# A change to a kernel

A Trainium2 kernel in raw Bass for eight cores. Each change is traced through the code before it is run; then its result is given, and at the end why.

## The inputs

From the reference program:

~~~python
D_MODEL = 1024
BATCH = 8
SEQ = 2048
DEPTH = 1
MIX_WIDTH = D_MODEL
CONV_WIDTH = D_MODEL // 2
ATTN_WIDTH = MIX_WIDTH - CONV_WIDTH
N_DIFF_HEADS = 4
DIFF_HEAD_DIM = ATTN_WIDTH // (2 * N_DIFF_HEADS)
DIFF_V_DIM = 2 * DIFF_HEAD_DIM
CONV_KERNEL = 31
CONV_PAD = (CONV_KERNEL - 1) // 2
ROPE_THETA = 10000.0
Q_BLOCK = 128
EPS = 1e-6
LN_EPS = 1e-5
IN_COLS = 3 * CONV_WIDTH + 4 * ATTN_WIDTH
def setup_inputs(seed: int = 0) -> dict:
    key = jax.random.key(seed)
    ks = jax.random.split(key, 18)
    f32 = jnp.float32
    nrm = lambda k, shape, sc: jax.random.normal(k, shape, f32) * sc
    return {
        "x": nrm(ks[0], (BATCH, SEQ, D_MODEL), 1.0),
        "norm_g": 1.0 + nrm(ks[1], (DEPTH, D_MODEL), 0.02),
        "w_in": nrm(ks[2], (DEPTH, D_MODEL, IN_COLS), D_MODEL ** -0.5),
        "conv_w": nrm(ks[3], (DEPTH, CONV_KERNEL, CONV_WIDTH), CONV_KERNEL ** -0.5),
        "conv_b": nrm(ks[4], (DEPTH, CONV_WIDTH), 0.02),
        "conv_ln_g": 1.0 + nrm(ks[5], (DEPTH, CONV_WIDTH), 0.02),
        "conv_ln_b": nrm(ks[6], (DEPTH, CONV_WIDTH), 0.02),
        "w_pw": nrm(ks[7], (DEPTH, CONV_WIDTH, CONV_WIDTH), CONV_WIDTH ** -0.5),
        "b_pw": nrm(ks[8], (DEPTH, CONV_WIDTH), 0.02),
        "lambda_q1": nrm(ks[9], (DEPTH, DIFF_HEAD_DIM), 0.1),
        "lambda_k1": nrm(ks[10], (DEPTH, DIFF_HEAD_DIM), 0.1),
        "lambda_q2": nrm(ks[11], (DEPTH, DIFF_HEAD_DIM), 0.1),
        "lambda_k2": nrm(ks[12], (DEPTH, DIFF_HEAD_DIM), 0.1),
        "head_norm_g": 1.0 + nrm(ks[13], (DEPTH, DIFF_V_DIM), 0.02),
        "w_out": nrm(ks[14], (DEPTH, MIX_WIDTH, D_MODEL), MIX_WIDTH ** -0.5),
        "final_norm_g": 1.0 + nrm(ks[15], (D_MODEL,), 0.02),
    }
~~~

## The kernel

This version passes the check below.

~~~python
import numpy as np
import ml_dtypes
import concourse.bass as bass
import concourse.mybir as mybir
from concourse.bass_utils import run_bass_kernel_spmd
F32 = mybir.dt.float32
BF16 = mybir.dt.bfloat16
ALU = mybir.AluOpType
AF = mybir.ActivationFunctionType
AX = mybir.AxisListType
S = 2048
D = 1024
C = 512
NT = S // 128
NCORES = 8
KW = 31
NPH = 4
TAU = S // NPH
NGR = C // 32
NBL = 9
HALO = 4
EPS = 1e-6
LN_EPS = 1e-5
LAM_INIT = 0.2
VW = 130
NP = NT // 2
NG_ITERS = 32 * NP
def build():
    nc = bass.Bass("TRN2", target_bir_lowering=False)
    def din(name, shape, dt=F32):
        return nc.dram_tensor(name, shape, dt, kind="ExternalInput").ap()
    x = din("x", [S, D])
    w_in = din("w_in", [7, 128, 4096])
    w_pw = din("w_pw", [C, C])
    lq1 = din("lq1", [1, 64])
    lk1 = din("lk1", [1, 64])
    lq2 = din("lq2", [1, 64])
    lk2 = din("lk2", [1, 64])
    w_out = din("w_out", [128, 8192])
    fin_g = din("fin_g", [1, D])
    cols = din("cols", [128, 64])
    taps = din("taps", [128, NGR * NBL * NPH])
    c_identb = din("c_identb", [128, 128], BF16)
    c_rot = din("c_rot", [128, 128], BF16)
    c_phase = din("c_phase", [128, 128], BF16)
    c_half = din("c_half", [128, 32])
    c_cos = din("c_cos", [128, S])
    c_sin = din("c_sin", [128, S])
    out = nc.dram_tensor("out", [S, D], F32, kind="ExternalOutput").ap()
    off = [16512]
    def sb(name, shape, dt, at=None):
        nbytes = int(np.prod(shape[1:])) * (2 if dt == BF16 else 4)
        if at is None:
            at = off[0]
            off[0] += (nbytes + 63) // 64 * 64
        return nc.alloc_sbuf_tensor_at(name, shape, dt, offset=at), at
    identb, _ = sb("identb", [128, 128], BF16)
    rotm, _ = sb("rotm", [128, 128], BF16)
    phm, _ = sb("phm", [128, 128], BF16)
    half, _ = sb("half", [128, 32], F32)
    colv, _ = sb("colv", [128, 64], F32)
    wtab, _ = sb("wtab", [128, NGR, NBL * NPH], F32)
    lam4, _ = sb("lam4", [128, 4, 64], F32)
    small, _ = sb("small", [128, 256], F32)
    hT, hT_at = sb("hT", [128, 8, S], BF16)
    wsl, W_at = sb("wsl", [128, 3, 8, 512], BF16)
    sga, sga_at = sb("sga", [128, 4, S], BF16)
    QT, QT_at = sb("QT", [128, 4, S], BF16)
    KT, KT_at = sb("KT", [128, 4, S], BF16)
    u2, u2_at = sb("u2", [128, NGR, TAU + 2 * HALO], BF16)
    Wc, Wc_at = sb("Wc", [128, 4, NBL, 128], BF16)
    Vg, V_at = sb("Vg", [128, NT, 4, VW], BF16)
    Gt, G_at = sb("Gt", [128, NT, 512], BF16)
    _, Z_at = sb("xs", [128, 4, D], F32)
    xnb, _ = sb("xnb", [128, 2, D], BF16)
    junk, _ = sb("junk", [128, D], BF16)
    thb, _ = sb("thb", [128, 2, 512], F32)
    qbb, _ = sb("qbb", [128, 2, 512], BF16)
    rt1, _ = sb("rt1", [128, 2, 512], F32)
    rt2, _ = sb("rt2", [128, 2, 512], F32)
    cb, cb_at = sb("cb", [128, 2, 512], BF16)
    csq, _ = sb("csq", [128, 2, 512], BF16)
    assert off[0] <= 229376, off[0]
    yT = hT
    xf_at = [base + 4096 * i for base in (Z_at, QT_at, KT_at, G_at) for i in range(4)]
    xf = [sb("xf%d" % t, [128, D], F32, at=xf_at[t])[0] for t in range(NT)]
    uT, _ = sb("uT", [128, 4, S], BF16, at=KT_at)
    cosT, _ = sb("cosT", [128, S], F32, at=Z_at)
    sinT, _ = sb("sinT", [128, S], F32, at=Z_at + 8192)
    cT, _ = sb("cT", [128, NGR, TAU], F32, at=Z_at)
    lnv, _ = sb("lnv", [128, 512], F32, at=Z_at + 32768)
    lnr, _ = sb("lnr", [128, 512], F32, at=Z_at + 34816)
    lnn, _ = sb("lnn", [128, 512], F32, at=cb_at)
    sT, _ = sb("sT", [128, NGR, TAU], BF16, at=u2_at)
    wpw, _ = sb("wpw", [128, NGR, 512], BF16, at=W_at + 8192)
    Eb, _ = sb("Eb", [128, 3, 2, 512], BF16, at=Z_at + 16384)
    at_t, _ = sb("at_t", [128, 2, 4, 128], F32, at=Z_at + 22528)
    at_o, _ = sb("at_o", [128, 2, 4, 128], F32, at=Z_at + 26624)
    yb, _ = sb("yb", [128, NT, 512], BF16, at=sga_at)
    wout, _ = sb("wout", [128, 8, D], BF16, at=W_at + 8192)
    rbuf, _ = sb("rbuf", [128, 3, D], F32, at=u2_at)
    fgB, _ = sb("fgB", [128, D], F32, at=u2_at + 12288)
    junk5, _ = sb("junk5", [128, D], BF16, at=Wc_at)
    PA = nc.alloc_psum_tensor("PA", [128, 4, 512], F32)
    PB = nc.alloc_psum_tensor("PB", [128, 4, 512], F32)
    PBb = PB[:].bitcast(BF16)
    pe, act, dve, pool, sp = nc.tensor, nc.scalar, nc.vector, nc.gpsimd, nc.sync
    sem = nc.alloc_semaphore
    d_c0, d_const, d_cs, d_u, d_wpw, d_wout, d_fg = [
        sem("d_" + n) for n in ("c0", "const", "cs", "u", "wpw", "wout", "fg")]
    d_x = [sem("d_x%d" % i) for i in range(NT)]
    d_w = [sem("d_w%d" % i) for i in range(3)]
    d_o = [sem("d_out%d" % i) for i in range(3)]
    s_xtp, s_pj, s_rot, s_cm, s_sm, s_pw, s_sc, s_pv, s_ybt, s_po = [
        sem("pe_" + n) for n in ("xtp", "proj", "rot", "conv", "stat", "pw", "score", "pv", "ybt", "po")]
    s_rms, s_lam, s_th, s_sga, s_qb, s_v, s_csq, s_g, s_la, s_sil, s_e, s_ybe, s_f = [
        sem("act_" + n) for n in ("rms", "lam", "tanh", "sga", "qb", "v", "csq", "gate", "lnstat", "silu", "exp",
                                  "ybe", "fin")]
    s_cst, s_xn, s_hT, s_u, s_t1, s_t2, s_wc, s_cv, s_lv, s_npd, s_ya, s_dr, s_red, s_res, s_out = [
        sem("dve_" + n) for n in ("const", "xn", "hT", "u", "t1", "t2", "wc", "conv", "lnstat", "norm", "ya", "drain",
                                  "red", "res", "out")]
    s_mem, s_rs, s_add, s_cb, s_npp, s_sq, s_hrs, s_tail = [
        sem("pool_" + n) for n in ("memset", "rs", "rope", "cb", "norm", "sq", "hrs", "tail")]
    SS1, RS1 = 0, 16
    LAMC = 40
    ZR = 48
    NZ = 64
    SSA = 72
    LNA = 80
    RSA = 88
    SS5, LN5, RS5 = 96, 112, 128
    HG = 150
    MS1, MHALF = 160, 176
    NG, CB, LG, LB, BP, HG0 = 0, 8, 24, 40, 56, 60
    xv = x.rearrange("(b p j) d -> j b p d", j=NPH, p=128)
    ov = out.rearrange("(b p j) d -> j b p d", j=NPH, p=128)
    SLAB_VALUE = [16, 16, 16, 32, 32, 32, 48]
    POOL_NORM = (3, 7, 11)
    neglam = small[:, LAMC + 5:LAMC + 6]
    def norm_wait(g):
        if g in POOL_NORM:
            return s_npp, 2 * POOL_NORM.index(g) + 2
        return s_npd, 2 * (g - sum(q < g for q in POOL_NORM)) + 2
    def prog_pe():
        pe.wait_ge(d_c0, 32)
        def transpose_x(t):
            b = t % 2
            pe.wait_ge(s_xn, t + 1)
            if t >= 2:
                pe.wait_ge(s_hT, t - 1)
            for dt in range(8):
                ins = pe.transpose(PBb[:, 2 + b, dt * 128:(dt + 1) * 128], xnb[:, b, dt * 128:(dt + 1) * 128],
                                   identb[:])
            ins.then_inc(s_xtp, 1)
        def wait_acc_free(g):
            g -= 4
            if g < 0:
                return
            if g < 16:
                pe.wait_ge(s_v, g + 1)
            elif g < 48:
                pe.wait_ge(s_u if g % 2 else s_th, g // 2 - 7)
            elif g < 64:
                pe.wait_ge(s_sga, g - 47)
            elif g < 96:
                pe.wait_ge(s_qb, g - 63)
                pe.wait_ge(s_t1, g - 63)
            else:
                pe.wait_ge(s_g, g - 95)
        def fm_group(g, slot, col, tc):
            wait_acc_free(g)
            for dt in range(8):
                ins = pe.matmul(PA[:, g % 4, :], lhsT=wsl[:, slot, dt, col * 128:(col + 1) * 128],
                                rhs=hT[:, dt, tc * 512:(tc + 1) * 512], start=(dt == 0), stop=(dt == 7))
            ins.then_inc(s_pj, 1)
        def tm_group(g, slot, tt):
            wait_acc_free(g)
            for dt in range(8):
                ins = pe.matmul(PA[:, g % 4, :], lhsT=hT[:, dt, tt * 128:(tt + 1) * 128],
                                rhs=wsl[:, slot, dt, :], start=(dt == 0), stop=(dt == 7))
            ins.then_inc(s_pj, 1)
        def rot(n):
            b = n % 2
            pe.wait_ge(s_qb, n + 1)
            if n >= 2:
                pe.wait_ge(s_t2, n - 1)
            pe.matmul(PB[:, b, :], lhsT=rotm[:], rhs=qbb[:, b, :], start=True, stop=True).then_inc(s_rot, 1)
        transpose_x(0)
        for t in range(NT):
            if t + 1 < NT:
                transpose_x(t + 1)
            pe.wait_ge(s_hT, t + 1)
            if t == 0:
                pe.wait_ge(d_w[0], SLAB_VALUE[0])
            tm_group(t, 0, t)
        for si in range(2):
            pe.wait_ge(d_w[1 + si], SLAB_VALUE[1 + si])
            for tc in range(4):
                for cl in range(2):
                    g = 16 + 16 * si + 4 * tc + 2 * cl
                    fm_group(g, 1 + si, cl, tc)
                    fm_group(g + 1, 1 + si, 2 + cl, tc)
        pe.wait_ge(d_w[0], SLAB_VALUE[3])
        for i in range(16):
            fm_group(48 + i, 0, i % 4, i // 4)
        pe.wait_ge(d_const, 16 * 8)
        for n in range(32):
            slot = 1 + n // 16
            if n % 16 == 0:
                pe.wait_ge(d_w[slot], SLAB_VALUE[4 + n // 16])
            fm_group(64 + n, slot, n % 4, n % 16 // 4)
            if n > 0:
                rot(n - 1)
        rot(31)
        def conv(g):
            if g < 2:
                pe.wait_ge(s_t2, 32)
            else:
                pe.wait_ge(s_cv, g - 1)
            pe.wait_ge(s_wc, g + 1)
            for b in range(NBL):
                ins = pe.matmul(PB[:, g % 2, :], lhsT=Wc[:, g % 4, b, :], rhs=u2[:, g, b:b + TAU], start=(b == 0),
                                stop=(b == NBL - 1))
            ins.then_inc(s_cm, 1)
        def stat(g):
            pe.wait_ge(s_cb, g + 1)
            pe.matmul(PB[:, 2, :], lhsT=phm[:], rhs=cb[:, g % 2, :], start=(g == 0), stop=(g == NGR - 1))
            pe.wait_ge(s_csq, g + 1)
            pe.matmul(PB[:, 3, :], lhsT=phm[:], rhs=csq[:, g % 2, :], start=(g == 0),
                      stop=(g == NGR - 1)).then_inc(s_sm, 1)
        pe.wait_ge(d_u, 16 * 32)
        pe.wait_ge(s_mem, 2)
        for g in range(NGR):
            conv(g)
            if g >= 2:
                stat(g - 2)
        stat(NGR - 2)
        stat(NGR - 1)
        pe.wait_ge(d_w[0], SLAB_VALUE[6])
        for tt in range(NT):
            tm_group(96 + tt, 0, tt)
        pe.wait_ge(d_wpw, 64)
        pe.wait_ge(s_g, 16)
        pe.wait_ge(s_lv, 2)
        for et in range(4):
            acc = PB if et % 2 else PA
            if et >= 2:
                pe.wait_ge(s_ya, 4 * (et - 1))
            for g in range(NGR):
                if et == 0:
                    pe.wait_ge(s_sil, g + 1)
                for j in range(NPH):
                    ins = pe.matmul(acc[:, j, :], lhsT=wpw[32 * j:32 * j + 32, g, et * 128:(et + 1) * 128],
                                    rhs=sT[32 * j:32 * j + 32, g, :], start=(g == 0), stop=(g == NGR - 1),
                                    tile_position=(32 * j, 0))
            ins.then_inc(s_pw, 1)
        def scores(g):
            r, p = g // NP, g % NP
            h, q8 = r // 8, r % 8
            if g >= 2:
                pe.wait_ge(s_e, g - 1)
            for kp in range(2):
                kt = 2 * p + kp
                for j in range(2):
                    ins = pe.matmul(PA[:, 2 * (g % 2) + j, kp * 256:(kp + 1) * 256],
                                    lhsT=KT[64 * j:64 * j + 64, h, kt * 128:(kt + 1) * 128],
                                    rhs=QT[64 * j:64 * j + 64, h, q8 * 256:(q8 + 1) * 256], start=True, stop=True,
                                    skip_group_check=True)
            ins.then_inc(s_sc, 1)
        def pv(g):
            r, p = g // NP, g % NP
            h, st = r // 8, r % 2
            if p == 0 and r >= 2:
                pe.wait_ge(s_dr, 5 * (r - 1))
            pe.wait_ge(s_e, g + 1)
            for kp in range(2):
                kt = 2 * p + kp
                for j in range(2):
                    for q2 in range(2):
                        ins = pe.matmul(PB[:, 2 * st + q2, j * 256:j * 256 + 129],
                                        lhsT=Eb[:, g % 3, j, kp * 256 + q2 * 128:kp * 256 + (q2 + 1) * 128],
                                        rhs=Vg[:, kt, h, 0:129], start=(kt == 0 and j == 0), stop=(kt == NT - 1),
                                        skip_group_check=True)
            ins.then_inc(s_pv, 1)
        pe.wait_ge(s_add, 32)
        pe.wait_ge(s_ya, 12)
        scores(0)
        scores(1)
        pe.wait_ge(s_ya, 16)
        for g in range(NG_ITERS):
            if g + 2 < NG_ITERS:
                scores(g + 2)
            pv(g)
        def yb_transpose(pi):
            b = pi % 2
            if pi >= 2:
                pe.wait_ge(s_ybe, pi - 1)
            for tl in range(2):
                for hh in range(4):
                    ins = pe.transpose(PBb[:, b, (tl * 4 + hh) * 128:(tl * 4 + hh + 1) * 128],
                                       yb[:, pi * 2 + tl, hh * 128:(hh + 1) * 128], identb[:])
            ins.then_inc(s_ybt, 1)
        def out_tile(t):
            a = t % 2
            pe.wait_ge(s_ybe, t // 2 + 1)
            if t < 2:
                pe.wait_ge(s_e, NG_ITERS)
            else:
                pe.wait_ge(s_res, t - 1)
            for hf in range(2):
                for ft in range(8):
                    ins = pe.matmul(PA[:, 2 * a + hf, :], lhsT=yT[:, ft, t * 128:(t + 1) * 128],
                                    rhs=wout[:, ft, hf * 512:(hf + 1) * 512], start=(ft == 0), stop=(ft == 7))
            ins.then_inc(s_po, 1)
        pe.wait_ge(s_dr, 155)
        pe.wait_ge(s_tail, 30)
        for pi in range(6):
            yb_transpose(pi)
        pe.wait_ge(d_wout, 16)
        for t in range(4):
            out_tile(t)
        pe.wait_ge(s_tail, 32)
        yb_transpose(6)
        yb_transpose(7)
        for t in range(4, NT):
            out_tile(t)
    def prog_act():
        act.dma_start(out=identb[:], in_=c_identb).then_inc(d_c0, 16)
        act.dma_start(out=colv[:], in_=cols).then_inc(d_c0, 16)
        def row_sum(t):
            act.wait_ge(d_x[t], 16)
            if t > 0:
                act.wait_ge(s_rms, t)
            act.activation(out=junk[:], in_=xf[t][:], func=AF.Square,
                           accum_out=small[:, SS1 + t:SS1 + t + 1]).then_inc(s_rms, 1)
        for t in range(3):
            row_sum(t)
        for t in range(NT):
            if t + 3 < NT:
                row_sum(t + 3)
            act.wait_ge(s_pj, t + 1)
            act.activation(out=Vg[:, t, :, 0:128], in_=PA[:, t % 4, :].rearrange("p (h e) -> p h e", h=4),
                           func=AF.Copy).then_inc(s_v, 1)
        act.wait_ge(s_cst, 3)
        act.activation(out=small[:, LAMC + 2:LAMC + 4], in_=small[:, LAMC:LAMC + 2], func=AF.Exp).then_inc(s_lam, 1)
        for p in range(16):
            act.wait_ge(s_pj, 17 + 2 * p)
            if p >= 2:
                act.wait_ge(s_u, p - 1)
            act.activation(out=thb[:, p % 2, :], in_=PA[:, 2 * p % 4, :], func=AF.Tanh, scale=0.5).then_inc(s_th, 1)
        for i in range(16):
            act.wait_ge(s_pj, 49 + i)
            act.activation(out=sga[:, i % 4, i // 4 * 512:(i // 4 + 1) * 512], in_=PA[:, i % 4, :],
                           func=AF.Silu).then_inc(s_sga, 1)
        for n in range(32):
            act.wait_ge(s_pj, 65 + n)
            if n >= 2:
                act.wait_ge(s_rot, n - 1)
            act.activation(out=qbb[:, n % 2, :], in_=PA[:, n % 4, :], func=AF.Copy).then_inc(s_qb, 1)
        for g in range(NGR):
            act.wait_ge(s_cv, g + 1)
            if g >= 2:
                act.wait_ge(s_sm, g - 1)
            act.activation(out=csq[:, g % 2, :], in_=cT[:, g, :], func=AF.Square).then_inc(s_csq, 1)
        act.wait_ge(s_sm, NGR)
        act.activation(out=lnv[:], in_=PB[:, 2, :], func=AF.Square).then_inc(s_la, 1)
        act.wait_ge(s_lv, 1)
        act.activation(out=lnr[:], in_=lnv[:], func=AF.Ln, bias=LN_EPS).then_inc(s_la, 1)
        act.wait_ge(s_la, 2)
        act.activation(out=lnr[:], in_=lnr[:], func=AF.Exp, scale=-0.5).then_inc(s_la, 1)
        for i in range(NT):
            act.wait_ge(s_pj, 97 + i)
            act.activation(out=Gt[:, i, :], in_=PA[:, i % 4, :], func=AF.Silu).then_inc(s_g, 1)
            act.wait_ge(*norm_wait(i))
            act.activation(out=sT[:, i, :], in_=cT[:, i, :], func=AF.Silu, scale=colv[:, LG + i:LG + i + 1],
                           bias=colv[:, LB + i:LB + i + 1]).then_inc(s_sil, 1)
        act.wait_ge(s_sil, NGR)
        for g in range(NG_ITERS):
            act.wait_ge(s_sc, g + 1)
            if g >= 3:
                act.wait_ge(s_pv, g - 2)
            act.activation(out=Eb[:, g % 3, :, :], in_=PA[:, 2 * (g % 2):2 * (g % 2) + 2, :], func=AF.Exp,
                           scale=0.125).then_inc(s_e, 1)
        def yb_copy(pi):
            act.wait_ge(s_ybt, pi + 1)
            act.activation(out=yT[:, 4:8, pi * 256:(pi + 1) * 256].rearrange("p h (t i) -> p t h i", t=2),
                           in_=PBb[:, pi % 2, :].rearrange("p (t h i) -> p t h i", t=2, h=4), func=AF.Copy,
                           scale=small[:, HG:HG + 1]).then_inc(s_ybe, 1)
        for pi in range(6):
            yb_copy(pi)
        def fin(t):
            act.wait_ge(s_res, t + 1)
            act.activation(out=junk5[:], in_=rbuf[:, t % 3, :], func=AF.Square,
                           accum_out=small[:, SS5 + t:SS5 + t + 1]).then_inc(s_f, 1)
            act.wait_ge(s_f, 3 * t + 1)
            act.activation(out=small[:, LN5 + t:LN5 + t + 1], in_=small[:, SS5 + t:SS5 + t + 1], func=AF.Ln,
                           scale=1.0 / D, bias=EPS).then_inc(s_f, 1)
            act.wait_ge(s_f, 3 * t + 2)
            act.activation(out=small[:, RS5 + t:RS5 + t + 1], in_=small[:, LN5 + t:LN5 + t + 1], func=AF.Exp,
                           scale=-0.5).then_inc(s_f, 1)
        for t in range(4):
            fin(t)
        yb_copy(6)
        yb_copy(7)
        for t in range(4, NT):
            fin(t)
    def prog_dve():
        dve.wait_ge(d_c0, 32)
        def normalise(t):
            dve.wait_ge(s_rs, 2 * t + 2)
            dve.wait_ge(d_x[t], 16)
            if t >= 2:
                dve.wait_ge(s_xtp, t - 1)
            dve.tensor_scalar(out=xnb[:, t % 2, :], in0=xf[t][:], scalar1=small[:, RS1 + t:RS1 + t + 1],
                              scalar2=None, op0=ALU.mult).then_inc(s_xn, 1)
        def evacuate_hT(t):
            dve.wait_ge(s_xtp, t + 1)
            dve.tensor_tensor(out=hT[:, :, t * 128:(t + 1) * 128],
                              in0=PBb[:, 2 + t % 2, :].rearrange("p (dt i) -> p dt i", dt=8),
                              in1=colv[:, NG:NG + 8].unsqueeze(2).to_broadcast([128, 8, 128]),
                              op=ALU.mult).then_inc(s_hT, 1)
        normalise(0)
        for t in range(1, NT):
            normalise(t)
            evacuate_hT(t - 1)
        evacuate_hT(NT - 1)
        dve.tensor_scalar(out=small[:, HG:HG + 1], in0=colv[:, HG0:HG0 + 1], scalar1=1.0 - LAM_INIT, scalar2=None,
                          op0=ALU.mult).then_inc(s_cst, 1)
        dve.wait_ge(d_const, 16 * 8)
        dve.tensor_tensor(out=lam4[:, 0, :], in0=lam4[:, 0, :], in1=lam4[:, 1, :], op=ALU.mult)
        dve.tensor_tensor(out=lam4[:, 2, :], in0=lam4[:, 2, :], in1=lam4[:, 3, :], op=ALU.mult).then_inc(s_cst, 1)
        dve.wait_ge(s_cst, 2)
        dve.tensor_reduce(out=small[:, LAMC:LAMC + 2], in_=lam4[:].rearrange("p (a b) d -> p a b d", b=2)[:, :, 0, :],
                          axis=AX.X, op=ALU.add).then_inc(s_cst, 1)
        dve.wait_ge(s_lam, 1)
        dve.tensor_tensor(out=small[:, LAMC + 4:LAMC + 5], in0=small[:, LAMC + 3:LAMC + 4],
                          in1=small[:, LAMC + 2:LAMC + 3], op=ALU.subtract).then_inc(s_cst, 1)
        dve.wait_ge(s_cst, 4)
        dve.tensor_scalar(out=neglam, in0=small[:, LAMC + 4:LAMC + 5], scalar1=-LAM_INIT, scalar2=None,
                          op0=ALU.add).then_inc(s_cst, 1)
        dve.wait_ge(s_cst, 5)
        for p in range(16):
            dve.wait_ge(s_pj, 18 + 2 * p)
            dve.wait_ge(s_th, p + 1)
            ct, tc = p // 8 * 2 + p % 2, p % 8 // 2
            dve.scalar_tensor_tensor(out=uT[:, ct, tc * 512:(tc + 1) * 512], in0=thb[:, p % 2, :],
                                     scalar=1.0, in1=PA[:, (2 * p + 1) % 4, :], op0=ALU.add,
                                     op1=ALU.mult).then_inc(s_u, 1)
        def rope_sin(n):
            dve.wait_ge(s_rot, n + 1)
            dve.tensor_tensor(out=rt2[:, n % 2, :], in0=PB[:, n % 2, :],
                              in1=sinT[:, n % 16 // 4 * 512:(n % 16 // 4 + 1) * 512], op=ALU.mult).then_inc(s_t2, 1)
        dve.wait_ge(d_cs, 32)
        for n in range(32):
            tc = n % 16 // 4
            if n > 0:
                rope_sin(n - 1)
            dve.wait_ge(s_pj, 65 + n)
            dve.wait_ge(s_qb, n + 1)
            if n >= 2:
                dve.wait_ge(s_add, n - 1)
            dve.tensor_tensor(out=rt1[:, n % 2, :], in0=PA[:, n % 4, :], in1=cosT[:, tc * 512:(tc + 1) * 512],
                              op=ALU.mult).then_inc(s_t1, 1)
        rope_sin(31)
        def band(g):
            if g >= 4:
                dve.wait_ge(s_cm, g - 3)
            dve.tensor_tensor(out=Wc[:, g % 4, :, :].rearrange("p b (q c) -> p (b q) c", c=32),
                              in0=wtab[:, g, :].unsqueeze(2).to_broadcast([128, NBL * NPH, 32]),
                              in1=half[:].unsqueeze(1).to_broadcast([128, NBL * NPH, 32]),
                              op=ALU.mult).then_inc(s_wc, 1)
        for g in range(4):
            band(g)
        dve.wait_ge(s_add, 32)
        for g in range(NGR):
            dve.wait_ge(s_cm, g + 1)
            dve.tensor_scalar(out=cT[:, g, :], in0=PB[:, g % 2, :], scalar1=colv[:, CB + g:CB + g + 1], scalar2=None,
                              op0=ALU.add).then_inc(s_cv, 1)
            if g + 4 < NGR:
                band(g + 4)
        dve.wait_ge(s_la, 1)
        dve.tensor_tensor(out=lnv[:], in0=PB[:, 3, :], in1=lnv[:], op=ALU.subtract).then_inc(s_lv, 1)
        dve.wait_ge(s_la, 3)
        dve.scalar_tensor_tensor(out=lnn[:], in0=PB[:, 2, :], scalar=-1.0, in1=lnr[:], op0=ALU.mult,
                                 op1=ALU.mult).then_inc(s_lv, 1)
        dve.wait_ge(s_lv, 2)
        n = 0
        for g in range(NGR):
            if g in POOL_NORM:
                continue
            dve.tensor_tensor(out=cT[:, g, :], in0=cT[:, g, :], in1=lnr[:], op=ALU.mult).then_inc(s_npd, 1)
            dve.wait_ge(s_npd, n + 1)
            dve.tensor_tensor(out=cT[:, g, :], in0=cT[:, g, :], in1=lnn[:], op=ALU.add).then_inc(s_npd, 1)
            n += 2
        dve.wait_ge(s_sga, 16)
        for et in range(4):
            acc = PB if et % 2 else PA
            dve.wait_ge(s_pw, et + 1)
            for j in range(NPH):
                dve.scalar_tensor_tensor(out=yT[:, et, j * 512:(j + 1) * 512], in0=acc[:, j, :],
                                         scalar=colv[:, BP + et:BP + et + 1], in1=sga[:, et, j * 512:(j + 1) * 512],
                                         op0=ALU.add, op1=ALU.mult).then_inc(s_ya, 1)
        def drain(r):
            st, sr, hh = r % 2, r // 2, r % 2
            rb = sr % 2
            Ov = PB[:, 2 * st:2 * st + 2, :].rearrange("p b (j c) -> p b j c", j=2)
            zr = small[:, ZR + 8 * rb + 4 * hh:ZR + 8 * rb + 4 * hh + 4].rearrange("p (b j) -> p b j", j=2)
            nzc = small[:, NZ + 4 * rb + 2 * hh:NZ + 4 * rb + 2 * hh + 2]
            dve.wait_ge(s_pv, 8 * r + 8)
            if hh == 0 and sr >= 2:
                dve.wait_ge(s_tail, 2 * (sr - 1))
            dve.reciprocal(out=zr, in_=Ov[:, :, :, 128]).then_inc(s_dr, 1)
            dve.wait_ge(s_dr, 5 * r + 1)
            dve.tensor_scalar(out=nzc, in0=zr[:, :, 1], scalar1=neglam, scalar2=None, op0=ALU.mult).then_inc(s_dr, 1)
            dve.tensor_tensor(out=at_o[:, rb, 2 * hh:2 * hh + 2, :], in0=Ov[:, :, 0, 0:128],
                              in1=zr[:, :, 0].unsqueeze(2).to_broadcast([128, 2, 128]),
                              op=ALU.mult).then_inc(s_dr, 1)
            dve.wait_ge(s_dr, 5 * r + 3)
            for q2 in range(2):
                dve.scalar_tensor_tensor(out=at_o[:, rb, 2 * hh + q2, :], in0=Ov[:, q2, 1, 0:128],
                                         scalar=nzc[:, q2:q2 + 1], in1=at_o[:, rb, 2 * hh + q2, :], op0=ALU.mult,
                                         op1=ALU.add).then_inc(s_dr, 1)
        def square_sum(sr):
            rb = sr % 2
            dve.wait_ge(s_sq, sr + 1)
            dve.tensor_reduce(out=small[:, SSA + 4 * rb:SSA + 4 * rb + 4], in_=at_t[:, rb, :, :], axis=AX.X,
                              op=ALU.add).then_inc(s_red, 1)
        dve.wait_ge(s_sil, NGR)
        for r in range(32):
            drain(r)
            if r % 2 == 1:
                square_sum(r // 2)
        def residual(t):
            dve.wait_ge(s_po, t + 1)
            dve.wait_ge(d_x[t % 4], 16 * (2 + t // 4))
            if t >= 3:
                dve.wait_ge(d_o[t % 3], 16 * (t // 3))
            dve.tensor_tensor(out=rbuf[:, t % 3, :].rearrange("p (a c) -> p a c", a=2),
                              in0=PA[:, 2 * (t % 2):2 * (t % 2) + 2, :],
                              in1=xf[t % 4][:].rearrange("p (a c) -> p a c", a=2), op=ALU.add).then_inc(s_res, 1)
        def final_norm(t):
            dve.wait_ge(s_f, 3 * t + 3)
            dve.scalar_tensor_tensor(out=rbuf[:, t % 3, :], in0=rbuf[:, t % 3, :],
                                     scalar=small[:, RS5 + t:RS5 + t + 1], in1=fgB[:], op0=ALU.mult,
                                     op1=ALU.mult).then_inc(s_out, 1)
        residual(0)
        dve.wait_ge(d_fg, 16)
        for t in range(1, NT):
            residual(t)
            final_norm(t - 1)
        final_norm(NT - 1)
    def prog_pool():
        def load_slab(si):
            pool.dma_start(out=wsl[:, si % 3, :, :], in_=w_in[si].rearrange("p (dt c) -> p dt c", dt=8)).then_inc(
                d_w[si % 3], 16)
        load_slab(0)
        pool.memset(u2[:, :, 0:HALO], 0.0).then_inc(s_mem, 1)
        pool.memset(u2[:, :, HALO + TAU:TAU + 2 * HALO], 0.0).then_inc(s_mem, 1)
        pool.memset(Vg[:, :, :, 128:130], 1.0).then_inc(s_mem, 1)
        pool.memset(small[:, MHALF:MHALF + 4], -0.5).then_inc(s_mem, 1)
        pool.wait_ge(s_mem, 4)
        for t in range(NT):
            pool.wait_ge(s_rms, t + 1)
            pool.tensor_scalar(out=small[:, MS1 + t:MS1 + t + 1], in0=small[:, SS1 + t:SS1 + t + 1], scalar1=1.0 / D,
                               scalar2=EPS, op0=ALU.mult, op1=ALU.add).then_inc(s_rs, 1)
            pool.wait_ge(s_rs, 2 * t + 1)
            pool.tensor_tensor(out=small[:, RS1 + t:RS1 + t + 1], in0=small[:, MS1 + t:MS1 + t + 1],
                               in1=small[:, MHALF:MHALF + 1], op=ALU.pow).then_inc(s_rs, 1)
            if t == 13:
                load_slab(1)
        load_slab(2)
        pool.wait_ge(s_pj, 16)
        load_slab(3)
        pool.wait_ge(s_pj, 32)
        load_slab(4)
        pool.wait_ge(s_pj, 48)
        load_slab(5)
        for n in range(32):
            if n == 0:
                pool.wait_ge(s_pj, 64)
                load_slab(6)
            if n == 16:
                pool.wait_ge(d_u, 16 * 32)
            ct, tc = n % 4, n % 16 // 4
            pool.wait_ge(s_t2, n + 1)
            pool.wait_ge(s_t1, n + 1)
            if n < 16:
                pool.tensor_tensor(
                    out=QT[:, ct, :].rearrange("p (a i r) -> p r a i", a=4, r=16)[:, 4 * tc:4 * tc + 4, :, :],
                    in0=rt1[:, n % 2, :].rearrange("p (r a i) -> p r a i", r=4, a=4),
                    in1=rt2[:, n % 2, :].rearrange("p (r a i) -> p r a i", r=4, a=4),
                    op=ALU.add).then_inc(s_add, 1)
            else:
                pool.tensor_tensor(out=KT[:, ct, tc * 512:(tc + 1) * 512], in0=rt1[:, n % 2, :],
                                   in1=rt2[:, n % 2, :], op=ALU.add).then_inc(s_add, 1)
        pool.wait_ge(s_pj, 96)
        for j in range(NPH):
            pool.dma_start(out=wpw[32 * j:32 * j + 32, :, :],
                           in_=w_pw.rearrange("(g c) e -> c g e", c=32)).then_inc(d_wpw, 16)
        for g in range(NGR):
            pool.wait_ge(s_cv, g + 1)
            if g >= 2:
                pool.wait_ge(s_sm, g - 1)
            pool.tensor_copy(out=cb[:, g % 2, :], in_=cT[:, g, :]).then_inc(s_cb, 1)
        pool.wait_ge(s_la, 3)
        pool.wait_ge(s_lv, 2)
        for i, g in enumerate(POOL_NORM):
            pool.tensor_tensor(out=cT[:, g, :], in0=cT[:, g, :], in1=lnr[:], op=ALU.mult).then_inc(s_npp, 1)
            pool.wait_ge(s_npp, 2 * i + 1)
            pool.tensor_tensor(out=cT[:, g, :], in0=cT[:, g, :], in1=lnn[:], op=ALU.add).then_inc(s_npp, 1)
        pool.wait_ge(s_pw, 4)
        pool.dma_start(out=wout[:], in_=w_out.rearrange("p (ft d) -> p ft d", ft=8)).then_inc(d_wout, 16)
        def square(sr):
            rb = sr % 2
            pool.wait_ge(s_dr, 10 * sr + 10)
            pool.tensor_tensor(out=at_t[:, rb, :, :], in0=at_o[:, rb, :, :], in1=at_o[:, rb, :, :],
                               op=ALU.mult).then_inc(s_sq, 1)
        def tail(sr):
            rb, h, qc = sr % 2, sr // 4, sr % 4
            pool.wait_ge(s_red, sr + 1)
            pool.tensor_scalar(out=small[:, LNA + 4 * rb:LNA + 4 * rb + 4], in0=small[:, SSA + 4 * rb:SSA + 4 * rb + 4],
                               scalar1=1.0 / 128, scalar2=EPS, op0=ALU.mult, op1=ALU.add).then_inc(s_hrs, 1)
            pool.wait_ge(s_hrs, 2 * sr + 1)
            pool.tensor_tensor(out=small[:, RSA + 4 * rb:RSA + 4 * rb + 4], in0=small[:, LNA + 4 * rb:LNA + 4 * rb + 4],
                               in1=small[:, MHALF:MHALF + 4], op=ALU.pow).then_inc(s_hrs, 1)
            pool.wait_ge(s_hrs, 2 * sr + 2)
            pool.tensor_tensor(out=at_o[:, rb, :, :], in0=at_o[:, rb, :, :],
                               in1=small[:, RSA + 4 * rb:RSA + 4 * rb + 4].unsqueeze(2).to_broadcast([128, 4, 128]),
                               op=ALU.mult).then_inc(s_tail, 1)
            pool.wait_ge(s_tail, 2 * sr + 1)
            pool.tensor_tensor(out=yb[:, qc * 4:(qc + 1) * 4, h * 128:(h + 1) * 128], in0=at_o[:, rb, :, :],
                               in1=Gt[:, qc * 4:(qc + 1) * 4, h * 128:(h + 1) * 128], op=ALU.mult).then_inc(s_tail, 1)
        pool.wait_ge(s_ya, 16)
        pool.wait_ge(s_mem, 4)
        for sr in range(16):
            square(sr)
            tail(sr)
    def prog_sp():
        def load_x(t):
            sp.dma_start(out=xf[t][:], in_=xv[t // 4, t % 4]).then_inc(d_x[t], 16)
        for t in range(NT):
            load_x(t)
        for dst, src in ((rotm[:], c_rot), (phm[:], c_phase), (half[:], c_half),
                         (wtab[:], taps.rearrange("p (g b) -> p g b", g=NGR)),
                         (lam4[:, 0, :], lq1.partition_broadcast(128)),
                         (lam4[:, 1, :], lk1.partition_broadcast(128)), (lam4[:, 2, :], lq2.partition_broadcast(128)),
                         (lam4[:, 3, :], lk2.partition_broadcast(128))):
            sp.dma_start(out=dst, in_=src).then_inc(d_const, 16)
        sp.wait_ge(s_xn, 16)
        sp.wait_ge(s_rms, 16)
        sp.dma_start(out=cosT[:], in_=c_cos).then_inc(d_cs, 16)
        sp.dma_start(out=sinT[:], in_=c_sin).then_inc(d_cs, 16)
        for si in range(2):
            for tc in range(4):
                sp.wait_ge(s_u, 8 * si + 2 * tc + 2)
                for q in range(4):
                    sp.dma_start(
                        out=u2[32 * tc:32 * tc + 32, :, HALO:HALO + TAU].rearrange(
                            "p (ct q) t -> p q ct t", q=4)[:, q, 2 * si:2 * si + 2, :],
                        in_=uT[32 * q:32 * q + 32, 2 * si:2 * si + 2, tc * 512:(tc + 1) * 512]).then_inc(d_u, 16)
        sp.wait_ge(s_sil, NGR)
        def load_xr(t):
            sp.dma_start(out=xf[t % 4][:], in_=xv[t // 4, t % 4]).then_inc(d_x[t % 4], 16)
        for t in range(4):
            load_xr(t)
        sp.wait_ge(s_pw, 4)
        sp.dma_start(out=fgB[:], in_=fin_g.partition_broadcast(128)).then_inc(d_fg, 16)
        for t in range(NT + 1):
            if t + 4 < NT:
                sp.wait_ge(s_res, t + 1)
                load_xr(t + 4)
            if t >= 1:
                sp.wait_ge(s_out, t)
                sp.dma_start(out=ov[(t - 1) // 4, (t - 1) % 4],
                             in_=rbuf[:, (t - 1) % 3, :]).then_inc(d_o[(t - 1) % 3], 16)
        sp.wait_ge(d_o[0], 96)
        sp.wait_ge(d_o[1], 80)
        sp.wait_ge(d_o[2], 80)
    prog_pe()
    prog_act()
    prog_dve()
    prog_pool()
    prog_sp()
    return nc
def _order():
    p = np.arange(S)
    return NPH * (p % TAU) + p // TAU
def _consts():
    idb = np.eye(128, dtype=np.float32).astype(ml_dtypes.bfloat16)
    rot = np.zeros((128, 128), dtype=np.float32)
    for p2 in range(128):
        d = p2 % 64
        if d < 32:
            rot[p2 + 32, p2] = -1.0
        else:
            rot[p2 - 32, p2] = 1.0
    phase = np.kron(np.eye(NPH), np.full((32, 32), 1.0 / C)).astype(np.float32)
    half = np.tile(0.5 * np.eye(32, dtype=np.float32), (NPH, 1))
    inv_freq = (1.0 / (np.float32(10000.0) ** (np.arange(32, dtype=np.float32) * np.float32(2.0) / np.float32(64)))).astype(np.float32)
    pos = _order().astype(np.float32)
    ang = (pos[None, :] * inv_freq[:, None]).astype(np.float32)
    idx = (np.arange(128) % 64) % 32
    cosT = np.cos(ang)[idx].astype(np.float32)
    sinT = np.sin(ang)[idx].astype(np.float32)
    return {"c_identb": idb, "c_rot": rot.astype(ml_dtypes.bfloat16), "c_phase": phase.astype(ml_dtypes.bfloat16),
            "c_half": half, "c_cos": np.ascontiguousarray(cosT), "c_sin": np.ascontiguousarray(sinT)}
def _tap_layout(conv_w):
    w = conv_w.reshape(KW, NGR, 32)
    tab = np.zeros((NPH, 32, NGR, NBL, NPH), dtype=np.float32)
    for j in range(NPH):
        for b in range(NBL):
            for q in range(NPH):
                k = 4 * b - 1 + j - q
                if 0 <= k < KW:
                    tab[j, :, :, b, q] = w[k].T
    return tab.reshape(128, NGR * NBL * NPH)
def _slab_layout(w):
    cols = [range(2560, 3072), list(range(512, 768)) + list(range(0, 256)),
            list(range(768, 1024)) + list(range(256, 512)), range(1024, 1536), range(1536, 2048), range(2048, 2560),
            range(3072, 3584)]
    return np.ascontiguousarray(
        np.stack([w[:, list(c)].reshape(8, 128, 512).transpose(1, 0, 2).reshape(128, 4096) for c in cols]))
def _group_layout(v):
    return np.tile(v.reshape(NGR, 32).T, (NPH, 1))
def kernel(x, norm_g, w_in, conv_w, conv_b, conv_ln_g, conv_ln_b, w_pw, b_pw, lambda_q1, lambda_k1,
           lambda_q2, lambda_k2, head_norm_g, w_out, final_norm_g):
    f = lambda a: np.ascontiguousarray(np.asarray(a, dtype=np.float32))
    cols = np.zeros((128, 64), dtype=np.float32)
    cols[:, 0:8] = f(norm_g).reshape(8, 128).T
    cols[:, 8:24] = _group_layout(f(conv_b))
    cols[:, 24:40] = _group_layout(f(conv_ln_g))
    cols[:, 40:56] = _group_layout(f(conv_ln_b))
    cols[:, 56:60] = f(b_pw).reshape(4, 128).T
    cols[:, 60] = f(head_norm_g).reshape(128)
    shared = {
        "w_in": _slab_layout(f(w_in).reshape(D, 3584)),
        "w_pw": f(w_pw).reshape(C, C),
        "lq1": f(lambda_q1).reshape(1, 64),
        "lk1": f(lambda_k1).reshape(1, 64),
        "lq2": f(lambda_q2).reshape(1, 64),
        "lk2": f(lambda_k2).reshape(1, 64),
        "w_out": np.ascontiguousarray(f(w_out).reshape(8, 128, D).transpose(1, 0, 2).reshape(128, 8192)),
        "fin_g": f(final_norm_g).reshape(1, D),
        "cols": cols,
        "taps": _tap_layout(f(conv_w)),
    }
    shared.update(_consts())
    xf = f(x)
    in_maps = []
    for c in range(NCORES):
        m = dict(shared)
        m["x"] = np.ascontiguousarray(xf[c])
        in_maps.append(m)
    nc = build()
    res = run_bass_kernel_spmd(nc, in_maps, core_ids=list(range(NCORES)))
    outp = np.stack([np.asarray(res.results[c]["out"]) for c in range(NCORES)], axis=0).astype(np.float32)
    return outp
~~~

## The check

Each version is built for the chip and then run in the instruction-level simulator with its race detector on. The run must end, and the outputs must be finite and agree with the reference within bounds. A version can fail by a data race, a semaphore race, a deadlock, NaN or inf, wrong values, a read of memory that it has not written, or a refusal by the build. The simulator fills memory that was never written with NaN and refuses most reads of bytes that still belong to an earlier tile.

## Change 1, to the kernel above

~~~diff
--- before.py
+++ after.py
@@ -41,7 +41,6 @@
     cols = din("cols", [128, 64])
     taps = din("taps", [128, NGR * NBL * NPH])
     c_identb = din("c_identb", [128, 128], BF16)
-    c_rot = din("c_rot", [128, 128], BF16)
     c_phase = din("c_phase", [128, 128], BF16)
     c_half = din("c_half", [128, 32])
     c_cos = din("c_cos", [128, S])
@@ -55,7 +54,6 @@
             off[0] += (nbytes + 63) // 64 * 64
         return nc.alloc_sbuf_tensor_at(name, shape, dt, offset=at), at
     identb, _ = sb("identb", [128, 128], BF16)
-    rotm, _ = sb("rotm", [128, 128], BF16)
     phm, _ = sb("phm", [128, 128], BF16)
     half, _ = sb("half", [128, 32], F32)
     colv, _ = sb("colv", [128, 64], F32)
@@ -75,9 +73,7 @@
     xnb, _ = sb("xnb", [128, 2, D], BF16)
     junk, _ = sb("junk", [128, D], BF16)
     thb, _ = sb("thb", [128, 2, 512], F32)
-    qbb, _ = sb("qbb", [128, 2, 512], BF16)
-    rt1, _ = sb("rt1", [128, 2, 512], F32)
-    rt2, _ = sb("rt2", [128, 2, 512], F32)
+    sb("rope", [128, 5120], BF16)
     cb, cb_at = sb("cb", [128, 2, 512], BF16)
     csq, _ = sb("csq", [128, 2, 512], BF16)
     assert off[0] <= 229376, off[0]
@@ -87,6 +83,10 @@
     uT, _ = sb("uT", [128, 4, S], BF16, at=KT_at)
     cosT, _ = sb("cosT", [128, S], F32, at=Z_at)
     sinT, _ = sb("sinT", [128, S], F32, at=Z_at + 8192)
+    qb4, _ = sb("qb4", [128, 4, 512], BF16, at=Z_at + 16384)
+    qs4, _ = sb("qs4", [128, 4, 512], BF16, at=Z_at + 20480)
+    rc4, _ = sb("rc4", [128, 4, 512], F32, at=Z_at + 24576)
+    rs2, _ = sb("rs2", [128, 2, 512], F32, at=Z_at + 32768)
     cT, _ = sb("cT", [128, NGR, TAU], F32, at=Z_at)
     lnv, _ = sb("lnv", [128, 512], F32, at=Z_at + 32768)
     lnr, _ = sb("lnr", [128, 512], F32, at=Z_at + 34816)
@@ -109,10 +109,11 @@
     d_c0, d_const, d_cs, d_u, d_wpw, d_wout, d_fg = [
         sem("d_" + n) for n in ("c0", "const", "cs", "u", "wpw", "wout", "fg")]
     d_x = [sem("d_x%d" % i) for i in range(NT)]
+    d_q = [sem("d_q%d" % i) for i in range(4)]
     d_w = [sem("d_w%d" % i) for i in range(3)]
     d_o = [sem("d_out%d" % i) for i in range(3)]
-    s_xtp, s_pj, s_rot, s_cm, s_sm, s_pw, s_sc, s_pv, s_ybt, s_po = [
-        sem("pe_" + n) for n in ("xtp", "proj", "rot", "conv", "stat", "pw", "score", "pv", "ybt", "po")]
+    s_xtp, s_pj, s_cm, s_sm, s_pw, s_sc, s_pv, s_ybt, s_po = [
+        sem("pe_" + n) for n in ("xtp", "proj", "conv", "stat", "pw", "score", "pv", "ybt", "po")]
     s_rms, s_lam, s_th, s_sga, s_qb, s_v, s_csq, s_g, s_la, s_sil, s_e, s_ybe, s_f = [
         sem("act_" + n) for n in ("rms", "lam", "tanh", "sga", "qb", "v", "csq", "gate", "lnstat", "silu", "exp",
                                   "ybe", "fin")]
@@ -160,11 +161,12 @@
                 pe.wait_ge(s_v, g + 1)
             elif g < 48:
                 pe.wait_ge(s_u if g % 2 else s_th, g // 2 - 7)
-            elif g < 64:
-                pe.wait_ge(s_sga, g - 47)
+            elif g < 80 and g % 2 == 0:
+                pe.wait_ge(s_sga, (g - 48) // 2 + 1)
             elif g < 96:
-                pe.wait_ge(s_qb, g - 63)
-                pe.wait_ge(s_t1, g - 63)
+                n = (g - 49) // 2 if g < 80 else g - 64
+                pe.wait_ge(s_qb, n + 1)
+                pe.wait_ge(s_t1, n + 1)
             else:
                 pe.wait_ge(s_g, g - 95)
         def fm_group(g, slot, col, tc):
@@ -179,12 +181,6 @@
                 ins = pe.matmul(PA[:, g % 4, :], lhsT=hT[:, dt, tt * 128:(tt + 1) * 128],
                                 rhs=wsl[:, slot, dt, :], start=(dt == 0), stop=(dt == 7))
             ins.then_inc(s_pj, 1)
-        def rot(n):
-            b = n % 2
-            pe.wait_ge(s_qb, n + 1)
-            if n >= 2:
-                pe.wait_ge(s_t2, n - 1)
-            pe.matmul(PB[:, b, :], lhsT=rotm[:], rhs=qbb[:, b, :], start=True, stop=True).then_inc(s_rot, 1)
         transpose_x(0)
         for t in range(NT):
             if t + 1 < NT:
@@ -201,21 +197,16 @@
                     fm_group(g, 1 + si, cl, tc)
                     fm_group(g + 1, 1 + si, 2 + cl, tc)
         pe.wait_ge(d_w[0], SLAB_VALUE[3])
+        pe.wait_ge(d_w[1], SLAB_VALUE[4])
         for i in range(16):
-            fm_group(48 + i, 0, i % 4, i // 4)
-        pe.wait_ge(d_const, 16 * 8)
-        for n in range(32):
-            slot = 1 + n // 16
-            if n % 16 == 0:
-                pe.wait_ge(d_w[slot], SLAB_VALUE[4 + n // 16])
-            fm_group(64 + n, slot, n % 4, n % 16 // 4)
-            if n > 0:
-                rot(n - 1)
-        rot(31)
+            fm_group(48 + 2 * i, 0, i % 4, i // 4)
+            fm_group(49 + 2 * i, 1, i % 4, i // 4)
+        pe.wait_ge(d_const, 16 * 7)
+        pe.wait_ge(d_w[2], SLAB_VALUE[5])
+        for n in range(16):
+            fm_group(80 + n, 2, n % 4, n // 4)
         def conv(g):
-            if g < 2:
-                pe.wait_ge(s_t2, 32)
-            else:
+            if g >= 2:
                 pe.wait_ge(s_cv, g - 1)
             pe.wait_ge(s_wc, g + 1)
             for b in range(NBL):
@@ -348,15 +339,19 @@
             if p >= 2:
                 act.wait_ge(s_u, p - 1)
             act.activation(out=thb[:, p % 2, :], in_=PA[:, 2 * p % 4, :], func=AF.Tanh, scale=0.5).then_inc(s_th, 1)
+        def rope_copy(n):
+            act.wait_ge(s_pj, 50 + 2 * n if n < 16 else 65 + n)
+            if n >= 4:
+                act.wait_ge(d_q[n % 4], 64 * (n // 4))
+            act.activation(out=qb4[:, n % 4, :], in_=PA[:, (49 + 2 * n if n < 16 else 64 + n) % 4, :],
+                           func=AF.Copy).then_inc(s_qb, 1)
         for i in range(16):
-            act.wait_ge(s_pj, 49 + i)
-            act.activation(out=sga[:, i % 4, i // 4 * 512:(i // 4 + 1) * 512], in_=PA[:, i % 4, :],
+            act.wait_ge(s_pj, 49 + 2 * i)
+            act.activation(out=sga[:, i % 4, i // 4 * 512:(i // 4 + 1) * 512], in_=PA[:, 2 * i % 4, :],
                            func=AF.Silu).then_inc(s_sga, 1)
-        for n in range(32):
-            act.wait_ge(s_pj, 65 + n)
-            if n >= 2:
-                act.wait_ge(s_rot, n - 1)
-            act.activation(out=qbb[:, n % 2, :], in_=PA[:, n % 4, :], func=AF.Copy).then_inc(s_qb, 1)
+            rope_copy(i)
+        for n in range(16, 32):
+            rope_copy(n)
         for g in range(NGR):
             act.wait_ge(s_cv, g + 1)
             if g >= 2:
@@ -426,7 +421,7 @@
         evacuate_hT(NT - 1)
         dve.tensor_scalar(out=small[:, HG:HG + 1], in0=colv[:, HG0:HG0 + 1], scalar1=1.0 - LAM_INIT, scalar2=None,
                           op0=ALU.mult).then_inc(s_cst, 1)
-        dve.wait_ge(d_const, 16 * 8)
+        dve.wait_ge(d_const, 16 * 7)
         dve.tensor_tensor(out=lam4[:, 0, :], in0=lam4[:, 0, :], in1=lam4[:, 1, :], op=ALU.mult)
         dve.tensor_tensor(out=lam4[:, 2, :], in0=lam4[:, 2, :], in1=lam4[:, 3, :], op=ALU.mult).then_inc(s_cst, 1)
         dve.wait_ge(s_cst, 2)
@@ -447,20 +442,24 @@
                                      scalar=1.0, in1=PA[:, (2 * p + 1) % 4, :], op0=ALU.add,
                                      op1=ALU.mult).then_inc(s_u, 1)
         def rope_sin(n):
-            dve.wait_ge(s_rot, n + 1)
-            dve.tensor_tensor(out=rt2[:, n % 2, :], in0=PB[:, n % 2, :],
-                              in1=sinT[:, n % 16 // 4 * 512:(n % 16 // 4 + 1) * 512], op=ALU.mult).then_inc(s_t2, 1)
-        dve.wait_ge(d_cs, 32)
-        for n in range(32):
-            tc = n % 16 // 4
-            if n > 0:
-                rope_sin(n - 1)
-            dve.wait_ge(s_pj, 65 + n)
-            dve.wait_ge(s_qb, n + 1)
+            dve.wait_ge(d_q[n % 4], 64 * (n // 4 + 1))
             if n >= 2:
                 dve.wait_ge(s_add, n - 1)
-            dve.tensor_tensor(out=rt1[:, n % 2, :], in0=PA[:, n % 4, :], in1=cosT[:, tc * 512:(tc + 1) * 512],
-                              op=ALU.mult).then_inc(s_t1, 1)
+            dve.tensor_tensor(out=rs2[:, n % 2, :], in0=qs4[:, n % 4, :],
+                              in1=sinT[:, n % 16 // 4 * 512:(n % 16 // 4 + 1) * 512], op=ALU.mult).then_inc(s_t2, 1)
+        def rope_cos(n):
+            dve.wait_ge(s_qb, n + 1)
+            if n >= 4:
+                dve.wait_ge(s_add, n - 3)
+            dve.tensor_tensor(out=rc4[:, n % 4, :], in0=PA[:, (49 + 2 * n if n < 16 else 64 + n) % 4, :],
+                              in1=cosT[:, n % 16 // 4 * 512:(n % 16 // 4 + 1) * 512], op=ALU.mult).then_inc(s_t1, 1)
+        dve.wait_ge(d_cs, 32)
+        dve.wait_ge(s_u, 16)
+        for n in range(32):
+            rope_cos(n)
+            if n >= 2:
+                rope_sin(n - 2)
+        rope_sin(30)
         rope_sin(31)
         def band(g):
             if g >= 4:
@@ -576,10 +575,9 @@
         pool.wait_ge(s_pj, 48)
         load_slab(5)
         for n in range(32):
-            if n == 0:
-                pool.wait_ge(s_pj, 64)
+            if n == 16:
+                pool.wait_ge(s_pj, 79)
                 load_slab(6)
-            if n == 16:
                 pool.wait_ge(d_u, 16 * 32)
             ct, tc = n % 4, n % 16 // 4
             pool.wait_ge(s_t2, n + 1)
@@ -587,12 +585,12 @@
             if n < 16:
                 pool.tensor_tensor(
                     out=QT[:, ct, :].rearrange("p (a i r) -> p r a i", a=4, r=16)[:, 4 * tc:4 * tc + 4, :, :],
-                    in0=rt1[:, n % 2, :].rearrange("p (r a i) -> p r a i", r=4, a=4),
-                    in1=rt2[:, n % 2, :].rearrange("p (r a i) -> p r a i", r=4, a=4),
+                    in0=rc4[:, n % 4, :].rearrange("p (r a i) -> p r a i", r=4, a=4),
+                    in1=rs2[:, n % 2, :].rearrange("p (r a i) -> p r a i", r=4, a=4),
                     op=ALU.add).then_inc(s_add, 1)
             else:
-                pool.tensor_tensor(out=KT[:, ct, tc * 512:(tc + 1) * 512], in0=rt1[:, n % 2, :],
-                                   in1=rt2[:, n % 2, :], op=ALU.add).then_inc(s_add, 1)
+                pool.tensor_tensor(out=KT[:, ct, tc * 512:(tc + 1) * 512], in0=rc4[:, n % 4, :],
+                                   in1=rs2[:, n % 2, :], op=ALU.add).then_inc(s_add, 1)
         pool.wait_ge(s_pj, 96)
         for j in range(NPH):
             pool.dma_start(out=wpw[32 * j:32 * j + 32, :, :],
@@ -640,7 +638,7 @@
             sp.dma_start(out=xf[t][:], in_=xv[t // 4, t % 4]).then_inc(d_x[t], 16)
         for t in range(NT):
             load_x(t)
-        for dst, src in ((rotm[:], c_rot), (phm[:], c_phase), (half[:], c_half),
+        for dst, src in ((phm[:], c_phase), (half[:], c_half),
                          (wtab[:], taps.rearrange("p (g b) -> p g b", g=NGR)),
                          (lam4[:, 0, :], lq1.partition_broadcast(128)),
                          (lam4[:, 1, :], lk1.partition_broadcast(128)), (lam4[:, 2, :], lq2.partition_broadcast(128)),
@@ -658,6 +656,13 @@
                         out=u2[32 * tc:32 * tc + 32, :, HALO:HALO + TAU].rearrange(
                             "p (ct q) t -> p q ct t", q=4)[:, q, 2 * si:2 * si + 2, :],
                         in_=uT[32 * q:32 * q + 32, 2 * si:2 * si + 2, tc * 512:(tc + 1) * 512]).then_inc(d_u, 16)
+        for n in range(32):
+            sp.wait_ge(s_qb, n + 1)
+            if n >= 4:
+                sp.wait_ge(s_t2, n - 3)
+            for blk in range(4):
+                sp.dma_start(out=qs4[32 * (blk ^ 1):32 * (blk ^ 1) + 32, n % 4, :],
+                             in_=qb4[32 * blk:32 * blk + 32, n % 4, :]).then_inc(d_q[n % 4], 16)
         sp.wait_ge(s_sil, NGR)
         def load_xr(t):
             sp.dma_start(out=xf[t % 4][:], in_=xv[t // 4, t % 4]).then_inc(d_x[t % 4], 16)
@@ -687,13 +692,6 @@
     return NPH * (p % TAU) + p // TAU
 def _consts():
     idb = np.eye(128, dtype=np.float32).astype(ml_dtypes.bfloat16)
-    rot = np.zeros((128, 128), dtype=np.float32)
-    for p2 in range(128):
-        d = p2 % 64
-        if d < 32:
-            rot[p2 + 32, p2] = -1.0
-        else:
-            rot[p2 - 32, p2] = 1.0
     phase = np.kron(np.eye(NPH), np.full((32, 32), 1.0 / C)).astype(np.float32)
     half = np.tile(0.5 * np.eye(32, dtype=np.float32), (NPH, 1))
     inv_freq = (1.0 / (np.float32(10000.0) ** (np.arange(32, dtype=np.float32) * np.float32(2.0) / np.float32(64)))).astype(np.float32)
@@ -701,8 +699,9 @@
     ang = (pos[None, :] * inv_freq[:, None]).astype(np.float32)
     idx = (np.arange(128) % 64) % 32
     cosT = np.cos(ang)[idx].astype(np.float32)
-    sinT = np.sin(ang)[idx].astype(np.float32)
-    return {"c_identb": idb, "c_rot": rot.astype(ml_dtypes.bfloat16), "c_phase": phase.astype(ml_dtypes.bfloat16),
+    sign = np.where(np.arange(128) % 64 < 32, -1.0, 1.0)
+    sinT = (np.sin(ang)[idx] * sign[:, None]).astype(np.float32)
+    return {"c_identb": idb, "c_phase": phase.astype(ml_dtypes.bfloat16),
             "c_half": half, "c_cos": np.ascontiguousarray(cosT), "c_sin": np.ascontiguousarray(sinT)}
 def _tap_layout(conv_w):
     w = conv_w.reshape(KW, NGR, 32)
~~~

### Trace

1. The hunks in order.
- `c_rot`, `rotm`: removed, both the input and the SBUF tile.
- `qbb`, `rt1`, `rt2` become an anonymous `rope` reservation.
- New overlays `qb4`, `qs4`, `rc4`, `rs2` at `Z_at + 16384` onward.
- Semaphores: `d_q[0..3]` added, `s_rot` removed.
- PE: `wait_acc_free` re-indexed. Conv-gate and Q groups interleave as g=48..79, K is 80..95. `rot` and the `s_t2` 32 wait in `conv` go. `d_const` becomes 16*7.
- ACT: `rope_copy` interleaved with the Silu.
- DVE: `rope_cos` reads PA, and `rope_sin` reads `qb4`'s swapped copy `qs4`.
- Pool: slab 6 moves to n==16; the adds read `rc4`/`rs2`.
- SP: one const load fewer; 32×4 partition-swapping DMAs.
- Host: `rot` gone, sign folded into `sinT`.

2. Space. `rope` is 5120*2 = 10240 bytes, equal to 2048+4096+4096. `rotm` frees 256. The total therefore shrinks, and `assert off[0] <= 229376` still holds.

3. Overlay bytes relative to `Z_at`: xs 0–16384, xnb –20480, junk –22528, thb –26624, rope –36864.
`qb4` is 16384–20480 (xnb), `qs4` 20480–24576 (junk and thb slot 0), `rc4` 24576–32768 (thb slot 1 and rope), `rs2` 32768–36864 (rope). They abut without crossing, and `cosT`/`sinT` stay within xs.

4. Are the old tenants finished?
- xnb: its readers are PE transposes, all issued before group 49. The first `qb4` write waits `s_pj` 50. The Trainium skill's TensorE page states that matmuls complete in program order, so the transposes are done.
- junk: SP has passed `sp.wait_ge(s_rms, 16)` before any `qs4` DMA.
- thb slot 0: the last u-loop wait on SP is 8+6+2 = 16 on `s_u`, so every thb read is over.
- thb slot 1: DVE runs `dve.wait_ge(s_u, 16)` before `rope_cos(0)`.

5. Later tenants. `cT` covers 0–32768 and is written after `dve.wait_ge(s_add, 32)`, which implies all reads of `rc4`, `qs4` and the tables. What of the DMA reads of `qb4`? DVE itself waits `d_q` to 64*8 on each of the four semaphores in `rope_sin(28..31)`. `lnv` and `lnr` over `rs2` come after `s_sm` 16, downstream of those adds through `s_cv` and `s_cb`.

6. PSUM bank release. `wait_acc_free` with g'=g-4:
- g=48: g'=44, `s_th` 15, tanh p=14 on bank 0. g=49: g'=45, `s_u` 15.
- g=52: g'=48, `s_sga` 1. g=53: g'=49, n=0, `s_qb` 1 and `s_t1` 1.
- g=82: g'=78, `s_sga` 16. g=83: g'=79, n=15, value 16.
- g=84: g'=80, n=16, value 17. The test `g < 80` sends even 80 to the rope branch, as needed.
- g=96..99: n=28..31. Later ones use `s_g` as before.

7. Readers' banks. Silu i reads `2 * i % 4`, equal to (48+2i)%4, after `s_pj` 49+2i. `rope_copy(n)` reads (49+2n)%4 after 50+2n for n<16, and (64+n)%4 after 65+n otherwise. At n=15 that is group 79 and `s_pj` 80; at n=16, group 80 and 81. `rope_cos(n)` follows `s_qb` n+1, so ACT and DVE do not read one bank together.

8. The missing `s_t2` 32 wait in `conv`. It protected PB banks 0 and 1 from the rotation. With `rot` gone, only conv writes those banks at this stage; the x transposes use banks 2 and 3, and PE waited `s_hT` 16. `s_wc` also places `conv(0)` behind `band(0)` and `rope_sin(31)`.

9. Ring slots.
- `qb4`: `rope_copy(4)` waits `d_q[0]` 64, so the four DMAs of n=0 have read slot 0. n=31 waits `d_q[3]` 448, the seven rounds through n=27.
- `qs4`: SP for n=4 waits `s_t2` 1, which is sin(0).
- `rc4`: cos(4) waits `s_add` 1, which is add(0). `rs2`: sin(2) waits `s_add` 1. Last: cos(31) wants 28, sin(31) wants 30; both match.

10. Could a `d_q` wait be met by mixed increments? The skill's DMA page warns of two in-flight DMAs sharing a semaphore. Four share one here, but each wait asks for the full 64 of a round. Round n+4 is issued only after `s_qb` n+5 (ACT having waited for round n) and `s_t2` n+1 (DVE's wait passed as well). Rounds never overlap, so the partial-count hazard is absent.

11. Deadlock. copy(n) needs DMA n-4, which needs copy(n-4) and sin(n-8). DVE reaches sin(n-8) after cos(n-6), needing copy(n-6). cos(n) needs add(n-4), needing sin(n-4), already issued at DVE trip n-2. Each of these chains leads from n back to a smaller n.
Pool at n=16 waits `s_pj` 79. Reaching group 78 needs `s_t1` 13, so cos(12) and `s_add` 9, already done by Pool. `d_u` 512 depends only on SP's earlier loop.

12. Slabs. Slot 0's last use is group 48+30 = 78, and its completion is `s_pj` 79, the value waited before `load_slab(6)`. Slab 4 is awaited at `d_w[1]` 32 before group 49, slab 5 at `d_w[2]` 32 before group 80. `wpw` over slots 1 and 2 waits `s_pj` 96; the count is 16+32+32+16 = 96.

13. Consts: `phm`, `half`, `wtab` and four `lam4` rows make 7, matching both `16 * 7` waits.

14. Values. The old rotation gave -q[p+32] for d<32 and q[p-32] otherwise. `qs4[32 * (blk ^ 1)...]` swaps adjacent 32-blocks, and `sign` is -1 for d<32. The copy is bf16 both ways, so products match. Slab 4 columns are Q and slab 5 K, as before; ct=n%4 and tc=n%16//4 agree with `fm_group`.

15. QT and KT destinations. QT's former tenants xf 4–7 were read under `s_xn` and the row sums, which precede these groups. KT adds start at n=16 behind `d_u` 512, so the DMA reads of uT are over.

16. Legality. `qs4` bf16 and `sinT` fp32 both start at partition 0, and Pool reads SBUF only. The swaps are plain 32-partition SBUF copies on SP with no cast. No reference to `rotm`, `s_rot`, `qbb`, `rt1` or `rt2` remains.

17. Weighing. No fault was found. The riskiest new access is the reuse of `qb4`/`qs4` slots by DMA, closed by `act.wait_ge(d_q[n % 4], 64 * (n // 4))` and `sp.wait_ge(s_t2, n - 3)`. The forecast is a pass.

Verdict before the run: it passes the check (chance of passing: 91 in 100).

### Result

The version passed the check. It also gave the right result on a Trainium2 chip.

## Why change 1 passed

A near version failed with a data race:

~~~text
RaceCondition: Single-core race (core 0)
WRITE(rc4_87) without proper synchronization with prior op READ(thb_62) which is DVE instruction #54, but this WRITE is only synchronized with DVE instructions through #53.
Prior Instruction I-7216 : DVE TensorScalarPtr out=[dt.bfloat16@uT_82_set+7680:[[8192, 128], [1, 512]]] in=[dt.float32@thb_62_set+512:[[1024, 128], [1, 512]], 1, dt.float32@PA_set+1536:[[2048, 128], [1, 512]]] op0=AluOpType.add reverse0=False op1=AluOpType.mult reverse1=False apply_transpose=False is_tensor_scalar_addr=False is_scalar_tensor_tensor=True is_tensor_tensor_scan=False negate_second_output=False  update:S[dve_u]++1
[cut]
~~~

From that version to this one:

~~~diff
--- before.py
+++ after.py
@@ -455,4 +455,5 @@
                               in1=cosT[:, n % 16 // 4 * 512:(n % 16 // 4 + 1) * 512], op=ALU.mult).then_inc(s_t1, 1)
         dve.wait_ge(d_cs, 32)
+        dve.wait_ge(s_u, 16)
         for n in range(32):
             rope_cos(n)
~~~

The easiest break is the overlay of `rc4` on the old `thb`. From `Z_at`, `thb` spans 22528–26624, so its slot 1 (24576–26624) is exactly `rc4` slot 0, the first thing `rope_cos(0)` writes. In the kernel before the change, `rt1` shared no bytes with `thb`, so no such pair existed.

The line that keeps it right is `dve.wait_ge(s_u, 16)`, the only difference from the near version. The message names the pair: the write to `rc4`, and DVE #54, which reads `thb` at +512 and `PA` at +1536 and writes `uT` at +7680. That is the u loop at p=15 (slot 1, bank 3, ct 3, tc 3).

Without the line, the wait before `rope_cos(0)` that reaches furthest along `s_u` is `s_qb` 1; `d_cs` 32 does not lead there. `s_qb` 1 leads through group 49, which waits `s_u` 15, so p=14 is covered and p=15 is not; this fits "only synchronized with DVE instructions through #53". The rule comes from the message: issue order on the DVE is not accepted as ordering a write behind an earlier read. The VectorE page speaks of same-engine read-after-write, not of this direction. The near version on a chip: not run.

The trace in hindsight. The forecast was right. Step 4 decided it: it places `thb` slot 1 under `rc4` and closes that with `dve.wait_ge(s_u, 16)` before `rope_cos(0)`, the line whose absence the near run reports. Step 6's group 49 with `s_u` 15 is the count that leaves p=15 uncovered without it. The overlay bytes, bank releases, ring waits, slab counts and the seven constants recount as written. The pass settles, for the simulator, the ring reuse of steps 9 and 10 and the cycle question of step 11; the chip's right result is reported separately.

To carry over. When a change overlays a new buffer on an old one used by the same engine, check that a semaphore wait covers the old buffer's last access, the final loop trip included, since a transitive wait may stop one trip short.
